# A change to a kernel

A Trainium2 kernel in raw Bass. Each change is traced through the code before it is run; then its result is given, and at the end why.

## The inputs

From the reference program:

~~~python
D_MODEL = 1024
BATCH = 1
SEQ = 256
DEPTH = 1
GRID_W = 64
CTX_LEN = 256
N_MIXERS = 4
N_MOD = 6
EPS = 1e-6
FFN_HIDDEN = -(-8 * D_MODEL // (3 * 256)) * 256
GLA_HEADS = 4
GLA_QK = D_MODEL // 2
GLA_VD = D_MODEL
GLA_DK = GLA_QK // GLA_HEADS
GLA_DV = GLA_VD // GLA_HEADS
GLA_RANK = 16
GLA_GATE_NORM = 16.0
GLA_CHUNK = 64
GLA_IN = 2 * GLA_QK + GLA_VD + D_MODEL + 2 * GLA_RANK
HY_SHORT = 3
HY_BANDS = 16
HY_EMB = 1 + 2 * HY_BANDS
HY_FILTER_DIM = 64
HY_DECAY_TARGET = 1e-2
HY_FAST_DECAY = 0.3
HY_SLOW_DECAY = 1.5
ML_HEADS = 4
ML_INNER = 2 * D_MODEL
ML_DH = ML_INNER // ML_HEADS
ML_BLOCK = 4
ML_NBLOCKS = ML_INNER // ML_BLOCK
ML_CONV = 3
ML_CHUNK = 64
S5_GROUP = 16
S5_GROUPS = D_MODEL // S5_GROUP
S5_STATE = 64
S5_DT_MIN = 1e-3
S5_DT_MAX = 1e-1
N_GLA = (DEPTH + 3) // N_MIXERS
N_HY = (DEPTH + 2) // N_MIXERS
N_ML = (DEPTH + 1) // N_MIXERS
N_S5 = DEPTH // N_MIXERS
DEPTH_2 = 2
HEAD_DIM = 64
ROPE_THETA = 10000.0
RMS_EPS = 1e-6
QBLK = 128
NEG_INF = -1e30
def setup_inputs(seed=0):
    out = dict(first_inputs(seed))
    for name, value in second_inputs(seed + 1).items():
        if name != "x":
            out[name + "_2"] = value
    return out
def setup_inputs(seed=0):
    import zlib
    import numpy as np
    out = dict(_drawn_inputs(seed))
    spreads = {}
    factors = {'gla_norm_g': 5.087, 'ev_q_norm_2': 7.09, 'ev_kv_norm_2': 3.753}
    for name, (base, spread) in spreads.items():
        noise = np.random.default_rng([zlib.crc32(name.encode()), seed]).standard_normal(out[name].shape)
        drawn = base * np.exp(spread * noise) if base else spread * noise
        out[name] = jnp.asarray(drawn.astype(out[name].dtype))
    for name, factor in factors.items():
        out[name] = (out[name] * factor).astype(out[name].dtype)
    return out
~~~

## The kernel

This version passes the check below. Parts that the changes do not touch are left out, as marked.

~~~python
from contextlib import ExitStack
import numpy as np
import concourse.bass as bass
from concourse import mybir
ACT = mybir.ActivationFunctionType
ALU = mybir.AluOpType
F32 = mybir.dt.float32
F32R = mybir.dt.float32r
BF16 = mybir.dt.bfloat16
U32 = mybir.dt.uint32
AX = mybir.AxisListType.X
P = 128
SEQ = 256
NT = SEQ // P
D = 1024
KD = D // P
EPS = 1e-6
GRID = 64
GH, GDK, GDV, RANK, CHUNK = 4, 128, 256, 16, 64
GLA_QK, GLA_V = GH * GDK, GH * GDV
GATE_NORM = 16.0
FF = 2816
FFC = FF // P
# ... lines 24 to 26 left out
NA_H, MLA_H, OD_H = 8, 8, 16
NOPE, ROPE, QR, KVR = 64, 32, 256, 128
MQ = NOPE + ROPE
DFF = 4 * D
MLP_RING = 4
MLP_LOOPS = DFF // 256 // MLP_RING
OD_PAIRS = OD_H // 2
RPB = NA_H * 15 * 31
NEG = -1e30
C_ID, C_GM, C_NM, C_MR, C_OM, C_OR, C_PM = 0, 128, 384, 896, 1024, 2048, 2304
C_ALL = 2816
VA_C, VA_CC, VA_NG, VA_MB, VA_QN, VA_KN, VA_BG, VA_N = 0, 8, 16, 48, 96, 98, 99, 107
# ... lines 39 to 80 left out
def program(nc, a, out):
    with ExitStack() as ctx:
# ... lines 83 to 86 left out
        bank = [ctx.enter_context(nc.psum_tensor(f"bank{i}", [P, 512], F32)) for i in range(8)]
# ... lines 88 to 91 left out
        def over(name, where, at, words):
            return nc.alloc_sbuf_tensor_at(name, [P, words], F32R, offset=areas[where] + 4 * at)
        pool = area("weight_pool", POOL)
        work = area("work", 21504)
        hTs = area("hT", 4096)
        res = sb("residual", [P, NT, D])
        normed = area("normed", NT * D)
        xn = normed[:, :].rearrange("p (t d) -> p t d", t=NT)
# ... lines 100 to 106 left out
        gnrow = sb("gnrow", [P, GDV])
        stat = sb("stat", [P, 192])
        zero = sb("zero", [P, 512], BF16)
# ... lines 110 to 113 left out
        skew = nc.dram_tensor("bias_copies", (GRID, RPB), F32).ap()
# ... lines 115 to 171 left out
        act_a = view(work, 16384, 2, 512)
        act_s = view(work, 19456, 2, 512)
        hT2 = [view(over(f"hT_{w}", "hT", 2048 * i, 2048), 0, KD, SEQ) for i, w in enumerate(("high", "low"))]
        mid2 = [view(over(f"hidden_{w}", "work", 17408 + 1024 * i, 1024), 0, 2, 512) for i, w in enumerate(("high", "low"))]
        ffU = [[over(f"ffn_up{j}_{w}", "work", at + 2048 * i, 2048) for i, w in enumerate(("high", "low"))]
# ... lines 177 to 187 stand in the diff
        EV_CHUNKS = ((15616, 18432), (0, 15424), (2048, 18432), (4096, 15424), (6144, 18432), (8192, 0))
        evW = [[over(f"ev_w{i}_high", "work" if i < 5 else "normed", hi, SLOT), over(f"ev_w{i}_low", "weight_pool", lo, SLOT)] for i, (lo, hi) in enumerate(EV_CHUNKS)]
# ... lines 190 to 209 left out
        raw = view(work, 6144, 2, 256)
        odT = view(work, 12800, KD, SEQ)
        frow = consts[:, C_OM:C_OM + D]
        na_mask = view(consts, C_NM, NT, SEQ)
        mrope = view(consts, C_MR, NT, 2, ROPE)
        omask = view(consts, C_OM, NT, 512)
# ... lines 216 to 229 stand in the diff
            od_ps od_raw od_v rot_ready qkT_ps qkT_out out_ready
            w_used out_used act_chain dve_chain""".split()
        s = {n: sem(n) for n in names}
# ... lines 233 to 235 left out
        def plan(key, at, parts, free, ring=None):
            e = Load()
            size = sum(int(np.prod(sh)) for _, sh, _ in parts)
            assert at + size <= POOL, key
            e.at, e.size, e.parts, e.free = at, size, parts, free
            name = ring or f"w_{key}"
            if parts[0][2] is not None:
                if name not in landed:
                    landed[name] = [sem(name), 0]
                landed[name][1] += 16 * len(parts)
                e.sem, e.value = landed[name][0], landed[name][1]
            e.after = {}
            for b in loads:
                if b.at < at + size and at < b.at + b.size:
                    e.after[b.free[0]] = max(b.free[1], e.after.get(b.free[0], 0))
            loads.append(e)
            return e
        def pv(e, i=0):
            off, sh, _ = e.parts[i]
# ... lines 255 to 257 left out
        gout = a["gla_w_out"][0].rearrange("(k p) n -> p k n", p=P)
# ... lines 259 to 264 left out
        odin = a["od_w_in_2"][0].rearrange("(k p) (g j m c) -> p k g j m c", p=P, g=3, j=3, c=P)
        odo = a["od_w_o_2"][0].rearrange("(k p) n -> p k n", p=P)
        w1v = a["mlp_w1_2"].rearrange("l (k p) (s c) -> l p k s c", p=P, c=256)
        w2v = a["mlp_w2_2"].rearrange("l (s f p) n -> l p s f n", p=P, f=2)
        L = {}
# ... lines 270 to 292 left out
        for i in (8, 9):
            for half in range(2):
                L["mod", i, half] = plan(f"mod{i}_{half}", 4096 * (i - 8) + 2048 * half,
                                         [(0, (4, 512), mod_v[:, 4 * half:4 * half + 4, i, :])], ("mod_rows", i + 1),
# ... lines 297 to 303 stand in the diff
        for f in range(FFC):
            if f == 2:
                for half in range(2):
                    L["mod", 11, half] = plan(f"mod11_{half}", 8192 + 2048 * half,
                                              [(0, (4, 512), mod_v[:, 4 * half:4 * half + 4, 11, :])], ("mod_rows", 12),
                                              ring=f"w_ring{(4, 0)[half]}")
# ... lines 310 to 317 left out
        L["uq"] = plan("ev_uq", 11264, [(0, (2, 768), uq)], ("mq_ps", 4), ring="w_ffn2")
        for i in range(2):
            L["eo", i] = plan(f"ev_out{i}", [8192, 12288][i], [(0, (4, D), evo[:, 4 * i:4 * i + 4, :])], ("out_used", 4 - i),
                              ring=f"w_ffn{i + 3}")
# ... lines 322 to 337 stand in the diff
            def __init__(self, eng, count):
                self.eng, self.count, self.base, self.k = eng, count, 0, 0
            def __call__(self, ins):
                ins.then_inc(self.count, 1)
                self.k += 1
                self.eng.wait_ge(self.count, self.base + self.k)
            def enter(self, i, per):
                self.saved, self.per = self.base + self.k, per
                self.base, self.k = self.saved + i * per, 0
            def leave(self, times):
                assert self.k == self.per, self.k
# ... lines 349 to 361 stand in the diff
        NS = 96
        U_OD = NA_H + MLA_H
        @block.sync
        def _(sp):
            def fetch(e):
                for name, value in e.after.items():
                    sp.wait_ge(s[name], value)
# ... lines 369 to 408 left out
            for t in range(NT):
                for h in range(2):
                    sp.wait_ge(s["out_ready"], 2 * t + h + 1)
                    sp.dma_start(out[0, t * P:t * P + P, 512 * h:512 * h + 512], xn[:, t, 512 * h:512 * h + 512]).then_inc(s["stored"], 16)
            sp.wait_ge(s["stored"], 16 * 2 * NT)
        @block.gpsimd
# ... lines 415 to 435 stand in the diff
                    v = rG[:, t, GDV * h:GDV * h + GDV]
                    g.tensor_tensor(v, v, gnrow[:, :], ALU.mult).then_inc(s["gr_ready"], 1)
            for k in range(6):
                g.wait_ge(s["go_hi"], k + 1)
# ... lines 440 to 446 stand in the diff
            g.wait_ge(s["w_used"], FFC)
            for t in range(NT):
                for hf in range(2):
                    r = 2 * t + hf
                    for rk in range(4):
                        src = bass.AP(skew.tensor, (rk - r + 7) * 31 + 15, [[RPB - 1, GRID], [15 * 31, NA_H], [1, GRID]])
                        g.dma_start(nabias[GRID * hf:GRID * hf + GRID, :, t, GRID * rk:GRID * rk + GRID], src)\
                         .then_inc(s["bias_loaded"], 16)
            g.wait_ge(s["bias_loaded"], 16 * 16)
# ... lines 456 to 463 stand in the diff
            for at, src in [(VA_C, a["c"]), (VA_CC, a["c_ctx"].rearrange("(o n) -> o n", o=1)), (VA_NG, a["norm_g"][0]),
                            (VA_MB, a["mod_b"]), (VA_QN, a["ev_q_norm_2"]), (VA_KN, a["ev_kv_norm_2"]),
                            (VA_BG, a["gla_b_gate"][0])]:
                o, n = src.shape
                act.dma_start(vec_rows(at, o * n // P), src.rearrange("o (r p) -> (o r) p", p=P))\
                   .then_inc(s["c_loaded" if at < VA_NG else "vecs_loaded"], 16)
# ... lines 470 to 484 left out
            def norm_stats(n, src, ready, count, before=None):
                junk = work[:, 0:D] if n < 2 else work[:, 20480:20480 + D]
# ... lines 487 to 493 left out
            def norm_evac(n, dst, gain, shift, order=by_sma, split=False):
                for b in (0, 2):
# ... lines 496 to 501 left out
                    if split:
                        for k in (2 * b, 2 * b + 1):
                            src = turned_bank(n, b)[:, 256 * (k - 2 * b):256 * (k - 2 * b) + 256]
                            ins = act.activation(by_sma(hT2[0][:, k, :]), order(src), ACT.Identity, scale=gain(k),
                                                 bias=shift(k) if shift else 0.0)
                        ins.then_inc(s["hT_hi"], 1)
# ... lines 508 to 514 stand in the diff
                    act.wait_ge(s["xT_ps"], 4 * n + i + 1)
                    for k in (2 * b, 2 * b + 1):
# ... lines 517 to 519 left out
            def high(dst, e, off, landed_at, done):
                act.wait_ge(e.sem, landed_at)
                act.activation(dst[:, :], pool[:, e.at + off:e.at + off + dst.shape[1]], ACT.Copy).then_inc(s[done], 1)
# ... lines 523 to 685 left out
            for k in range(2):
                act.activation(cT[:, k, :], bank[4][:, 256 * k:256 * k + 256], ACT.Copy,
                               scale=vecA[:, VA_QN + k:VA_QN + k + 1]).then_inc(s["cT_act"], 1)
# ... lines 689 to 714 left out
            def ev_exp(u):
# ... lines 716 to 718 left out
                for h in range(2):
                    half = slice(256 * h, 256 * h + 256)
                    src, scale = (bank[EV_SCORE[u % 4]][:, half], MQ ** -0.5) if u < MLA_H else (score[:, u % 2, half], 1.0)
# ... lines 722 to 729 left out
            for q in range(U_OD // 2 + 1):
# ... lines 731 to 733 left out
                    if q:
                        ev_turned(u - 2)
# ... lines 736 to 765 stand in the diff
                for j in range(MLP_RING):
                    step(MLP_LOOPS - 1, j, j + 2 < MLP_RING, j + 1 < MLP_RING)
            mlp(0)
# ... lines 769 to 776 stand in the diff
            act.activation(stat[:, NS + 32:NS + 34], stat[:, NS + 30:NS + 32], ACT.Sqrt, bias=eps, scale=1.0 / D).then_inc(s["std_ready"], 1)
            def od_values(m, par, g, t):
                act.wait_ge(s["od_ps"], 6 * m + (2 * g + t + 1))
# ... lines 780 to 785 left out
            def od_turned(m, par, g):
                act.wait_ge(s["qkT_ps"], 3 * m + (g + 1))
                act.activation(qkT[:, par, g, :], bank[2][:, :], ACT.Copy).then_inc(s["qkT_out"], 1)
            def od_col(par, j):
                return lambda _: rsum[:, 32 + 4 * par + j:33 + 4 * par + j]
            def od_pair(m, n, pm, pn):
                u = None if n is None else 4 * n + U_OD
                if m is not None:
# ... lines 794 to 802 stand in the diff
                if m is not None:
                    od_values(m, pm, 0, 1)
                    od_high(m, pm, 2, ("od_ps", 6 * m + 2))
# ... lines 806 to 833 left out
            act.wait_ge(s["pv_ps"], PV0 + 2 * OD_PAIRS)
            mlp_first(1)
            raw_square(6, 0, 9)
            raw_high(6, lambda k: vecB[:, VB_MLP + 8 + k:VB_MLP + 9 + k])
# ... lines 838 to 843 stand in the diff
            chain = Chain(dve, s["dve_chain"])
            dve.memset(stat[:, 90:91], EPS).then_inc(s["dve_init"], 1)
            dve.wait_ge(s["vec_ps"], 1)
            dve.tensor_copy(vecA[:, 0:VA_NG], bank[4][:, 0:VA_NG]).then_inc(s["vec_cols"], 1)
            def norm_scale(n, src, dst, before=None):
                at = NS + 6 * n
                for t in range(NT if before else 0):
                    before(t)
                for t in range(NT):
                    dve.wait_ge(s["std_ready"], STD_AT[n] + t + 1)
                    chain(dve.reciprocal(stat[:, at + 4 + t:at + 5 + t], stat[:, at + 2 + t:at + 3 + t]))
                    if n > 1 and t == 0:
                        dve.wait_ge(s["xT_ps"], 4 * n)
                    if n == 7:
                        for h in range(2):
                            half = slice(512 * h, 512 * h + 512)
                            dve.scalar_tensor_tensor(out=dst[:, t, half], in0=src[:, t, half], scalar=stat[:, at + 4 + t:at + 5 + t],
                                                     in1=frow[:, half], op0=ALU.mult, op1=ALU.mult).then_inc(s["out_ready"], 1)
                    else:
                        dve.tensor_scalar(dst[:, t, :], src[:, t, :], stat[:, at + 4 + t:at + 5 + t], None, ALU.mult)\
                           .then_inc(s["xn_ready"], 1)
            def norm_evac(n, dst, gain, shift, order=by_sma, split=False):
                for b in (1, 3):
                    dve.wait_ge(s["xT_ps"], 4 * n + b + 1)
                    for high in ((False, True) if split else (False,)):
                        for k in (2 * b, 2 * b + 1):
                            src, to = turned_bank(n, b)[:, 256 * (k - 2 * b):256 * (k - 2 * b) + 256], hT2[0][:, k, :] if high else dst(k)
# ... lines 871 to 882 left out
            def low(dst, whole, high, done):
                dve.tensor_tensor(dst, whole, high.bitcast(F32), ALU.subtract).then_inc(s[done], 1)
            def low_weights(pair, e, off, hi, count, done):
                dve.wait_ge(s[hi], count)
                low(pair[1][:, :], pool[:, e.at + off:e.at + off + pair[1].shape[1]], pair[0][:, :], done)
# ... lines 888 to 893 left out
                dve.tensor_tensor(cols, cols, bias, ALU.add).then_inc(s["mod_cols"], 1)
# ... lines 895 to 899 left out
            dve.tensor_copy(vecA[:, VA_NG:VA_N], bank[6][:, 0:VA_N - VA_NG]).then_inc(s["vec_cols"], 1)
            dve.wait_ge(s["vec_ps"], 3)
            dve.tensor_copy(vecB[:, :], bank[7][:, 0:VB_N]).then_inc(s["vec_cols"], 1)
# ... lines 903 to 1102 left out
            def split_hidden(j, n, product):
                whole, hi, lo = act_s[:, j % 2, 0:n], mid2[0][:, j % 2, 0:n], mid2[1][:, j % 2, 0:n]
                chain(dve.tensor_tensor(whole, *product, ALU.mult))
                chain(dve.tensor_copy(hi, whole))
                low(lo, whole, hi, "ff_mid")
# ... lines 1108 to 1150 left out
            dve.tensor_copy(rrow, bank[3][:, 0:256]).then_inc(s["row_out"], 1)
# ... lines 1152 to 1157 left out
                dve.tensor_tensor(a0, src, cos, ALU.mult).then_inc(s["dve_chain"], 1)
# ... lines 1159 to 1211 left out
            def neg_max(u, j, src, halves, scale, addend):
                dve.wait_ge(s["s_ps"], u + 1)
                v = bank[3 + j % 2][:, :].rearrange("p (a k) -> p a k", a=halves)
                dst = stat[:, 48 + 2 * (j % 4):48 + 2 * (j % 4) + halves]
# ... lines 1216 to 1224 left out
            def ev_max(u):
                dve.wait_ge(s["s_ps"], u + 1)
                v = bank[EV_SCORE[u % 4]][:, :].rearrange("p (a k) -> p a k", a=2)
                dst = stat[:, 48 + 2 * (u % 4):50 + 2 * (u % 4)]
# ... lines 1229 to 1246 left out
                dve.tensor_copy(oT[:, (p + 4) % 8, :], bank[EV_OUT[p % 2]][:, 0:SEQ]).then_inc(s["o_out"], 1)
# ... lines 1248 to 1258 left out
            def inverse_mean(n):
                at = NS + 6 * n
                dve.wait_ge(s["mean_ready"], 2 * (n - 3) + 2)
# ... lines 1262 to 1301 stand in the diff
                for j in range(MLP_RING):
                    step(MLP_LOOPS - 1, j, j + 2 < MLP_RING, j + 1 < MLP_RING)
            mlp(0)
            def od_low(m, par, g):
# ... lines 1306 to 1312 stand in the diff
            def od_rotate(m, par, g, t):
                dve.wait_ge(s["od_raw"], 6 * m + (2 * g + t + 1))
# ... lines 1315 to 1328 left out
            def od_out(n):
                dve.wait_ge(s["pv_ps"], 2 * n + (PV0 + 2))
                dve.tensor_copy(dilated(odT[:, n, :]), by_sma(bank[7][:, 0:SEQ])).then_inc(s["o_out"], 1)
# ... lines 1332 to 1366 left out
            for t in range(NT):
                update(4, t)
# ... lines 1369 to 1376 stand in the diff
            def landed_wait(e):
                pe.wait_ge(e.sem, e.value)
            pe.wait_ge(s["c_loaded"], 16 * 2)
            pe.wait_ge(s["consts_loaded"], 16)
            pe.transpose(bank[4][:, 0:VA_NG], hTs[0:VA_NG, 0:P], ident[0:VA_NG, 0:VA_NG]).then_inc(s["vec_ps"], 1)
# ... lines 1382 to 1392 left out
            def turn_raw(n, order=None):
                for t in range(NT):
                    pe.wait_ge(s["res_ready"], 2 * (n - 2) + t + 1)
                    for b in RAW_ORDER:
                        for k in (2 * b, 2 * b + 1):
                            to = turned_bank(n, b)[:, 256 * (k - 2 * b):256 * (k - 2 * b) + 256]
# ... lines 1399 to 1580 left out
            def split_mm(out_, left, right, start, stop, running=False):
                flag = {"skip_group_check": True} if running or not (start or stop) else {}
                mm(out_, left[0], right[0], start=start, stop=False, **flag)
                mm(out_, left[0], right[1], start=False, stop=False, **flag)
                return mm(out_, left[1], right[0], start=False, stop=stop, **flag)
            def both(pair, pick):
                return [pick(x) for x in pair]
# ... lines 1588 to 1604 left out
            for b in range(4):
                for k in range(4, KD):
                    ins = out_part(k, b)
                if b == 1:
                    ins.then_inc(s["y_half"], 1)
            ins.then_inc(s["out_used"], 1)
            mod_slice(10)
            mod_slice(11)
            mod_turn(10)
# ... lines 1614 to 1621 stand in the diff
                pe.wait_ge(s["loU_ready"], f + 1)
                if not isinstance(f, int) or f >= 2:
                    pe.wait_ge(s["ff_mid"], f - 1)
# ... lines 1625 to 1815 left out
            pe.wait_ge(s["o_out"], 7)
            ev_out(1, 4, 4).then_inc(s["out_used"], 1)
# ... lines 1818 to 1855 stand in the diff
            def od_proj(m, par, g, t):
                if t == 0:
# ... lines 1858 to 1866 left out
                ins.then_inc(s["od_ps"], 1)
            def od_place():
                pe.wait_ge(s["root_ready"], 2)
                for tile in range(NT):
# ... lines 1871 to 1877 stand in the diff
                    pe.wait_ge(s["qkT_out"], 3 * m + g)
                for j in range(2):
# ... lines 1880 to 1908 left out
            def od_out(t, k0, kn):
# ... lines 1910 to 1986 left out
def kernel(**inputs):
# ... lines 1988 to 1999 left out
    args["consts"] = nc.dram_tensor("in_consts_dram", table.shape, F32, kind="ExternalInput").ap()
# ... lines 2001 to 2004 left out
~~~

## The check

Each version is built for the chip and then run in the instruction-level simulator with its race detector on. The run must end, and the outputs must be finite and agree with the reference within bounds. A version can fail by a data race, a semaphore race, a deadlock, NaN or inf, wrong values, a read of memory that it has not written, or a refusal by the build. The simulator fills memory that was never written with NaN and refuses most reads of bytes that still belong to an earlier tile. The race detector takes semaphore waits and drains, with what follows from them, as order. Queue order serves between TensorE's matmuls and transposes, except in the row-tile case below; on another engine it does not order a compute instruction's write after an earlier compute instruction's read, whatever the distance. It also counts as data races, when nothing orders them, two engines on one PSUM bank and 32-partition quadrant, reads included; two matmuls from different row tiles of one tiling mode into one bank and quadrant; and two Pool instructions in which different Q7 cores both read or both write the same 16 partitions, the cores being counted from each operand's start partition. A wait on an engine's compute instruction covers its earlier compute instructions. Most reads of SBUF or PSUM bytes last written under another tensor's name are refused, padding included.

## Change 1, to the kernel above

~~~diff
--- before.py
+++ after.py
@@ -177,11 +177,20 @@
                for j, at in enumerate((0, 10240))]
         ffD = [[over(f"ffn_down{j}_{w}", "work", at + 4096 + 1024 * i, 1024) for i, w in enumerate(("high", "low"))]
                for j, at in enumerate((0, 10240))]
-        mlU = [[over(f"mlp_up{j}_{w}", "work", 8192 * j + 2048 * i, 2048) for i, w in enumerate(("high", "low"))] for j in range(2)]
-        mlD = [[over(f"mlp_down{j}_{w}", "work", 8192 * j + 4096 + 2048 * i, 2048) for i, w in enumerate(("high", "low"))]
-               for j in range(2)]
+        upH = [over(f"mlp_up{j}_high", "work", 2048 * j, 2048) for j in range(2)]
+        upL = [over(f"mlp_up_slot{j}_low", "weight_pool", 4096 * j, 2048) for j in range(MLP_RING)]
+        DOWN_AT = (4096, 15104)
+        downH = [over(f"mlp_down{j}_high", "work", at, 1536) for j, at in enumerate(DOWN_AT)]
+        downL = [over(f"mlp_down_slot{j}_low", "weight_pool", 4096 * j + 2560, 1536) for j in range(MLP_RING)]
+        mixedH = [over(f"mlp_sums{j}_high", "work", at + 1536, 2048) for j, at in enumerate(DOWN_AT)]
+        mixedL = [over(f"mlp_sums{j}_low", "work", at + 3584, 2048) for j, at in enumerate(DOWN_AT)]
+        mixed = [work[:, at + 3584:at + 5632] for at in DOWN_AT]
+        sqr2 = [[over(f"squares{j}_{w}", "work", at + 896 * i, 896) for j, at in enumerate((9728, 12800))] for i, w in enumerate(("high", "low"))]
+        squares = work[:, 11520:12544]
+        positive = work[:, 14592:15104]
+        ends = [work[:, at:at + 512] for at in (4096, 4608, 5120, 5632, 0, 512)]
         odW = [[over(f"od_w{j}_{w}", where, at + 3072 * i, 3072) for i, w in enumerate(("high", "low"))]
-               for j, (where, at) in enumerate((("weight_pool", 9216), ("work", 6656)))]
+               for j, (where, at) in enumerate((("weight_pool", 0), ("work", 6656)))]
         evC = [[over(f"ev_c{i}_{w}", where, at + step * i, 1664) for w, where, at, step in (("high", "work", 8192, 2048), ("low", "weight_pool", 12288, 1664))]
                for i in range(2)]
         QK_BANK = (6, 7, 2, 3, 6, 7, 6, 7)
@@ -216,14 +225,14 @@
         orope = view(consts, C_OR, NT, 2, HD)
         place = view(consts, C_PM, NT, SEQ)
         gmask = consts[:, C_GM:C_GM + 2 * P].bitcast(U32).rearrange("p (z i) -> p z i", z=2)
-        names = """c_loaded vecs_loaded consts_loaded x_loaded ctx_loaded small_loaded gain_loaded gate_w_loaded table_copied bias_loaded final_loaded stored
-            pool_zeroed zero_ready silc_zeroed dve_init vec_ps vec_cols silu_done mod_rows mod_loaded mod_copied mod_turned mod_cols eff_ready
-            std_ready mean_ready root_ready row_ps row_out ev_hi ev_lo place_ps place_ready xn_ready xT_ps hT_act hT_dve
+        names = """c_loaded vecs_loaded consts_loaded x_loaded ctx_loaded small_loaded gate_w_loaded tables_copied bias_loaded stored
+            pool_zeroed silc_zeroed dve_init vec_ps vec_cols silu_done mod_rows mod_loaded mod_copied mod_turned mod_cols eff_ready
+            std_ready mean_ready root_ready row_ps row_out ev_hi ev_lo xn_ready xT_ps hT_act hT_dve
             glr_ps glr_ready gate_ps gate_in gate_ln gate_sum exp_b decay_ready d_ready exp_d kd_ready ke_ready
             gla_hT_hi gla_hT_lo gla_hi gla_lo half_used proj_ps proj_out silu_r gr_ready keT_ps keT_act keT_dve sT_ps sT_ready upd_ps state_ready inter_ps o_ps o_sq o_sum o_std og_ready
             go_hi go_lo go_lo_dve ogT_ps ogT_hi ogT_lo rows_out rows_in y_half y_square y_gated y_std res_ready
             hiU_ready loU_ready hiD_ready loD_ready od_hi od_lo hT_hi hT_lo
-            ff_ps ff_act ff_mid
+            ff_ps ff_act ff_mid sums_ready squares_whole squares_high seven_ps seven_out seven_sum seven_rest
             c_ps c_std c_ready cT_ps cT_act cT_dve kpe_ready qk_ps qk_dve vn_ps vn_act vn_dve
             mk_ps mk_out mv_ps mv_out mq_ps mq_rot mqT_ps mqT_out bias_ready
             s_ps max_ready prob_ready prob_scaled pT_ps pT_ready pv_ps o_out
@@ -297,7 +306,7 @@
                                          ring=f"w_ring{2 * (i - 8) + half}")
         plan("gla_split", 10240, [(0, (8192,), None)], ("proj_ps", 20))
         for i in range(2):
-            L["go", i] = plan(f"gla_out{i}", [8192, 12288][i], [(0, (4, D), gout[:, 4 * i:4 * i + 4, :])], ("out_used", i + 1))
+            L["go", i] = plan(f"gla_out{i}", [8192, 12288][i], [(0, (4, D), gout[:, 4 * i:4 * i + 4, :])], ("out_used", i + 1), ring=f"w_mlp{i}")
         plan("gla_out_high", 16384, [(0, (2048,), None)], ("out_used", 2))
         FB = 3072
         L["ffn"] = []
@@ -322,16 +331,16 @@
         def plan_mlp(l):
             L["mlp", l] = []
             for st in range(MLP_RING * MLP_LOOPS):
-                L["mlp", l].append(plan(f"mlp{l}_{st}", 4096 * ((st + 2 * l) % MLP_RING),
+                L["mlp", l].append(plan(f"mlp{l}_{st}", 4096 * (st % MLP_RING),
                                         [(0, (KD, 256), w1v[l][:, :, st, :]), (2048, (2, D), w2v[l][:, st, :, :])],
-                                        ("loD_ready", FFC + 16 * l + st + 1),
+                                        ("w_used", FFC + 16 * l + st + 1),
                                         ring=f"w_mlp{st % MLP_RING}"))
         plan_mlp(0)
-        L["od"] = [plan(f"od{g}", 3072 * g, [(1024 * j, (KD, P), odin[:, :, g, j, m, :]) for j in range(3)],
+        L["od"] = [plan(f"od{g}", 6144 + 3072 * g, [(1024 * j, (KD, P), odin[:, :, g, j, m, :]) for j in range(3)],
                         ("od_lo", 3 * m + g + 1), ring=f"w_od{g}") for m in range(OD_PAIRS) for g in range(3)]
-        plan("od_split", 9216, [(0, (6144,), None)], ("od_ps", 6 * OD_PAIRS))
+        plan("od_split", 0, [(0, (6144,), None)], ("od_ps", 6 * OD_PAIRS))
         for i in range(2):
-            L["oo", i] = plan(f"od_out{i}", [0, 4096][i], [(0, (4, D), odo[:, 4 * i:4 * i + 4, :])], ("out_used", i + 5),
+            L["oo", i] = plan(f"od_out{i}", [8192, 12288][i], [(0, (4, D), odo[:, 4 * i:4 * i + 4, :])], ("out_used", i + 5),
                               ring=f"w_ring{i}")
         plan_mlp(1)
         class Chain:
@@ -349,13 +358,16 @@
                 self.base, self.k = self.saved + times * self.per, 0
         EV_SCORE, EV_OUT, PV0 = (0, 1, 3, 4), (2, 7), NA_H
         def turned_bank(n, b):
-            return bank[4 * n + b] if n < 2 else bank[(5, 4, 7, 6)[b]]
+            return bank[4 * n + b] if n < 2 else bank[{4: (6, 7, 4, 5), 5: (1, 0, 3, 2), 6: (6, 7, 4, 5)}.get(n, (5, 4, 7, 6))[b]]
         K_ORDER = (2, 3, 0, 1, 6, 7, 4, 5)
         RAW_ORDER = (1, 0, 3, 2)
         RAW_HI = {3: 2, 4: 6, 5: 10, 6: 14}
         STD_AT = {0: 0, 1: 2, 2: 4, 7: 8}
         def y_done(n):
-            return (s["w_used"], FFC + 16 * (n // 2)) if n % 2 else (s["out_used"], n + 2)
+            return (s["w_used"], FFC) if n == 1 else (s["out_used"], n + 2)
+        SEVEN = (("down", 0, 0), ("mixed", 2, 5), ("mixed", 1, 3), ("mixed", 3, 1), ("mixed", 0, 4), ("down", 2, 2), ("down", 1, 6))
+        def seven_scale(n, t):
+            return stat[:, 96 + 6 * (n + 1) + 4 + t:96 + 6 * (n + 1) + 5 + t]
         def lat_chunk(z, j):
             return j if z == 0 else 3 - j
         block = ctx.enter_context(nc.Block())
@@ -415,21 +427,21 @@
         def _(g):
             g.memset(silc[:, :, :], 0.0).then_inc(s["silc_zeroed"], 1)
             g.memset(wgate, 0.0).then_inc(s["pool_zeroed"], 1)
-            g.memset(zero[:, :], 0.0).then_inc(s["zero_ready"], 1)
+            g.memset(zero[:, :], 0.0).then_inc(s["pool_zeroed"], 1)
             g.wait_ge(s["pool_zeroed"], 1)
             for z in range(2):
                 for copy in range(4):
                     lo = 2 * RANK * copy + RANK * z
                     g.dma_start(wgate[lo:lo + RANK, GLA_QK * z:GLA_QK * z + GLA_QK], a["gla_w_gate"][0, z])\
                      .then_inc(s["gate_w_loaded"], 16)
-            g.dma_start(gnrow[:, :], a["gla_norm_g"][0].partition_broadcast(P)).then_inc(s["gain_loaded"], 16)
-            g.dma_start(skew, a["ev_rpb_2"].rearrange("o h r c -> o (h r c)").to_broadcast([GRID, RPB])).then_inc(s["table_copied"], 16)
+            g.dma_start(gnrow[:, :], a["gla_norm_g"][0].partition_broadcast(P)).then_inc(s["tables_copied"], 16)
+            g.dma_start(skew, a["ev_rpb_2"].rearrange("o h r c -> o (h r c)").to_broadcast([GRID, RPB])).then_inc(s["tables_copied"], 16)
             def gate_rows(n):
                 g.wait_ge(s["eff_ready"], 3 + 2 * n)
                 g.dma_start(gates[n].rearrange("(k p) -> p k", p=P), eff[:, 3 + n, :], allow_slow_non_contiguous=True).then_inc(s["rows_out"], 16)
                 g.wait_ge(s["rows_out"], 16 * n + 16)
                 g.dma_start(rows[:, n, :], gates[n].partition_broadcast(P)).then_inc(s["rows_in"], 16)
-            g.wait_ge(s["gain_loaded"], 16)
+            g.wait_ge(s["tables_copied"], 32)
             g.wait_ge(s["silu_r"], 4)
             for t in range(NT):
                 for h in range(GH):
@@ -440,7 +452,6 @@
                 e = L["go", k // 4]
                 g.tensor_tensor(goL[k][:, :], pool[:, e.at + D * (k % 4):e.at + D * (k % 4) + D], goH[k][:, :].bitcast(F32), ALU.subtract)\
                  .then_inc(s["go_lo"], 1)
-            g.wait_ge(s["table_copied"], 16)
             g.wait_ge(s["o_ps"], 1)
             gate_rows(0)
             gate_rows(1)
@@ -456,8 +467,39 @@
             g.wait_ge(s["consts_loaded"], 32)
             for h in range(NA_H):
                 g.tensor_tensor(nabias[:, h], nabias[:, h], na_mask, ALU.add).then_inc(s["bias_ready"], 1)
+            def mlp_sums(l, r, j):
+                e, per = L["mlp", l][j % MLP_RING], 16 * 2
+                raw, dst = pool[:, e.at + 2048:e.at + 4096], mixed[j % 2]
+                g.wait_ge(e.sem, r * per + (e.value + per * (j // MLP_RING)))
+                g.tensor_tensor(dst[:, 0:1024].rearrange("p (a c) -> p a c", a=2), raw[:, 0:512].unsqueeze(1).to_broadcast([P, 2, 512]),
+                                raw[:, 512:1536].rearrange("p (a c) -> p a c", a=2), ALU.subtract).then_inc(s["sums_ready"], 1)
+                g.wait_ge(s["sums_ready"], r * 16 + (64 * l + 4 * j + 1))
+                g.tensor_tensor(dst[:, 1024:1536], dst[:, 512:1024], raw[:, 512:1024], ALU.subtract).then_inc(s["sums_ready"], 1)
+                g.wait_ge(s["sums_ready"], r * 16 + (64 * l + 4 * j + 2))
+                g.tensor_tensor(dst[:, 1536:2048], dst[:, 1024:1536], raw[:, 1536:2048], ALU.add).then_inc(s["sums_ready"], 1)
+                g.wait_ge(s["sums_ready"], r * 16 + (64 * l + 4 * j + 3))
+                g.wait_ge(s["hiD_ready"], r * 8 + (FFC + 32 * l + 2 * j + 1))
+                g.tensor_tensor(downL[j % MLP_RING][:, :], raw[:, 512:2048], downH[j % 2][:, :].bitcast(F32), ALU.subtract).then_inc(s["sums_ready"], 1)
+            def mlp(l):
+                mlp_sums(l, 0, 0)
+                with g.Fori(0, MLP_LOOPS - 1) as i:
+                    for j in range(MLP_RING):
+                        g.wait_ge(s["w_used"], i * MLP_RING + (FFC + 16 * l + j))
+                        mlp_sums(l, i, j + 1)
+                for j in range(MLP_RING - 1):
+                    g.wait_ge(s["w_used"], (MLP_LOOPS - 1) * MLP_RING + (FFC + 16 * l + j))
+                    mlp_sums(l, MLP_LOOPS - 1, j + 1)
+                n, right = 3 + 2 * l, [res[:, 1, 0:512], res[:, 1, 512:1024]]
+                for i, (h, op) in enumerate(((1, ALU.add), (0, ALU.add), (0, ALU.subtract))):
+                    g.wait_ge(s["seven_out"], 4 * l + i + 2)
+                    if i == 2:
+                        g.wait_ge(s["seven_rest"], 3 * l + 2)
+                    g.tensor_tensor(right[h], right[h], ends[3 + i], op).then_inc(s["seven_rest"], 1)
+            g.wait_ge(s["o_out"], 8)
+            mlp(0)
             g.wait_ge(s["o_out"], 8 + OD_PAIRS)
-            g.dma_start(frow, a["norm_final_2"].partition_broadcast(P)).then_inc(s["final_loaded"], 16)
+            g.dma_start(frow, a["norm_final_2"].partition_broadcast(P)).then_inc(s["bias_loaded"], 16)
+            mlp(1)
         @block.scalar
         def _(act):
             chain = Chain(act, s["act_chain"])
@@ -508,7 +550,8 @@
             def raw_square(n, t, count):
                 act.wait_ge(s["res_ready"], count)
                 at = NS + 6 * n + t
-                act.activation(work[:, 20480:20480 + D], res[:, t, :], ACT.Square, accum_out=stat[:, at:at + 1]).then_inc(s["mean_ready"], 1)
+                junk = work[:, 20480:20480 + D] if n == 3 else xn[:, 0, :]
+                act.activation(junk, res[:, t, :], ACT.Square, accum_out=stat[:, at:at + 1]).then_inc(s["mean_ready"], 1)
                 act.wait_ge(s["mean_ready"], 2 * (n - 3) + t + 1)
             def raw_high(n, gain):
                 for i, b in enumerate(RAW_ORDER):
@@ -736,30 +779,52 @@
                 if q == 0:
                     act.wait_ge(s["vn_ps"], 2)
                     act.activation(vN[:, 1, :], bank[7][:, :], ACT.Copy, scale=stat[:, NS + 23:NS + 24]).then_inc(s["vn_act"], 1)
+            def mlp_high(l, r, j):
+                e, per = L["mlp", l][j % MLP_RING], 16 * 2
+                return e, r * per + (e.value + per * (j // MLP_RING))
+            def down_high(l, r, j):
+                e, landed_at = mlp_high(l, r, j)
+                high(downH[j % 2], e, 2560, landed_at, "hiD_ready")
+            def up_high(l, r, j):
+                e, landed_at = mlp_high(l, r, j)
+                high(upH[j % 2], e, 0, landed_at, "hiU_ready")
+            def mixed_high(l, r, j):
+                act.wait_ge(s["sums_ready"], r * 16 + (64 * l + 4 * j + 3))
+                act.activation(mixedH[j % 2][:, :], mixed[j % 2], ACT.Copy).then_inc(s["hiD_ready"], 1)
             def mlp_first(l):
-                e = L["mlp", l]
-                high(mlU[0][0], e[0], 0, e[0].value, "hiU_ready")
-                high(mlD[0][0], e[0], 2048, e[0].value, "hiD_ready")
-                high(mlU[1][0], e[1], 0, e[1].value, "hiU_ready")
+                up_high(l, 0, 0)
+                down_high(l, 0, 0)
+                up_high(l, 0, 1)
+                mixed_high(l, 0, 0)
+            def seven_out(l):
+                scale = seven_scale(3 + 2 * l, 1)
+                act.wait_ge(s["seven_ps"], 6 * l + 1)
+                act.activation(ends[0], bank[0][:, :], ACT.Copy).then_inc(s["seven_out"], 1)
+                act.activation(ends[3], bank[0][:, :], ACT.Copy, scale=scale).then_inc(s["seven_out"], 1)
+                act.wait_ge(s["seven_sum"], l + 1)
+                act.activation(ends[4], ends[1], ACT.Copy, scale=scale).then_inc(s["seven_out"], 1)
+                act.wait_ge(s["seven_ps"], 6 * l + 5)
+                act.activation(ends[5], bank[4][:, :], ACT.Copy, scale=scale).then_inc(s["seven_out"], 1)
             act.wait_ge(s["o_out"], 8)
             mlp_first(0)
             raw_square(4, 0, 5)
             raw_high(4, lambda k: vecB[:, VB_MLP + k:VB_MLP + k + 1])
             raw_square(4, 1, 6)
             def mlp(l):
-                first, per = L["mlp", l], 16 * 2
                 def step(r, j, n_up, n_down):
                     st = r * MLP_RING + (FFC + 16 * l + j)
                     act.wait_ge(s["ff_ps"], st + 1)
-                    act.wait_ge(s["ff_mid"], st - 1)
-                    act.activation(act_a[:, j % 2, :], bank[4 + j % 2][:, :], ACT.Relu).then_inc(s["ff_act"], 1)
-                    if n_up:
-                        e = first[(j + 2) % MLP_RING]
-                        high(mlU[j % 2][0], e, 0, r * per + (e.value + per * ((j + 2) // MLP_RING)), "hiU_ready")
+                    act.activation(positive, bank[7][:, :], ACT.Relu).then_inc(s["ff_act"], 1)
+                    act.wait_ge(s["squares_whole"], r * MLP_RING + (16 * l + j + 1))
+                    act.wait_ge(s["w_used"], st - 1)
+                    act.activation(sqr2[0][j % 2][:, :], squares[:, P:1024], ACT.Copy).then_inc(s["squares_high"], 1)
                     if n_down:
                         act.wait_ge(s["w_used"], st)
-                        e = first[(j + 1) % MLP_RING]
-                        high(mlD[(j + 1) % 2][0], e, 2048, r * per + (e.value + per * ((j + 1) // MLP_RING)), "hiD_ready")
+                        down_high(l, r, j + 1)
+                    if n_up:
+                        up_high(l, r, j + 2)
+                    if n_down:
+                        mixed_high(l, r, j + 1)
                 with act.Fori(0, MLP_LOOPS - 1) as i:
                     for j in range(MLP_RING):
                         step(i, j, True, True)
@@ -769,8 +834,9 @@
             def od_high(m, par, g, free):
                 act.wait_ge(s[free[0]], free[1])
                 high(odW[(3 * par + g) % 2][0], L["od"][g], 0, 48 * m + 48, "od_hi")
-            od_high(0, 0, 0, ("loD_ready", FFC + 16))
+            od_high(0, 0, 0, ("w_used", FFC + 14))
             act.activation(stat[:, 92:93], eps, ACT.Sqrt)
+            seven_out(0)
             raw_square(5, 0, 7)
             raw_high(5, lambda k: vecB[:, VB_MIX + 8 + k:VB_MIX + 9 + k])
             raw_square(5, 1, 8)
@@ -794,9 +860,9 @@
                     od_high(m, pm, 1, ("w_used", FFC + 16) if isinstance(m, int) and m == 0 else ("od_ps", 6 * m))
                     if n is None:
                         act.activation(stat[:, 92:93], eps, ACT.Exp)
-                        act.wait_ge(s["place_ps"], 1)
-                        act.activation(stat[:, 93:95], bank[3][:, 0:2], ACT.Copy).then_inc(s["place_ready"], 1)
-                        act.wait_ge(s["place_ready"], 1)
+                        act.wait_ge(s["row_ps"], 2)
+                        act.activation(stat[:, 93:95], bank[3][:, 0:2], ACT.Copy).then_inc(s["row_out"], 1)
+                        act.wait_ge(s["row_out"], 2)
                     od_values(m, pm, 0, 0)
                 if n is not None:
                     od_turned(n, pn, 2)
@@ -838,6 +904,7 @@
             raw_square(6, 1, 10)
             mlp(1)
             act.activation(stat[:, 92:93], eps, ACT.Sqrt)
+            seven_out(1)
             norm_stats(7, res, s["res_ready"], 12)
         @block.vector
         def _(dve):
@@ -1262,40 +1329,78 @@
                 chain(dve.tensor_scalar(stat[:, at + 2:at + 4], stat[:, at:at + 2], 1.0 / D, EPS, ALU.mult, ALU.add))
                 chain(dve.reciprocal(stat[:, at + 4:at + 6], stat[:, at + 2:at + 4]))
             def update(n, t):
-                dve.wait_ge(*((s["y_half"], n + 1) if t == 0 else y_done(n)))
+                dve.wait_ge(*((s["y_half"], 2 + n // 2) if t == 0 else y_done(n)))
                 for h in range(2):
                     v = res[:, t, 512 * h:512 * h + 512]
-                    if n % 2:
-                        at = NS + 6 * (n + 1) + 4 + t
-                        ins = dve.scalar_tensor_tensor(out=v, in0=bank[2 * t + h][:, :], scalar=stat[:, at:at + 1], in1=v,
-                                                       op0=ALU.mult, op1=ALU.add)
-                    else:
-                        ins = dve.tensor_tensor(v, v, bank[2 * t + h][:, :], ALU.add)
+                    ins = dve.tensor_tensor(v, v, bank[2 * t + h][:, :], ALU.add)
                 ins.then_inc(s["res_ready"], 1)
                 dve.wait_ge(s["res_ready"], 2 * n + t + 1)
+            def seven_update(l, t):
+                n = 3 + 2 * l
+                left, right = res[:, t, 0:512], res[:, t, 512:1024]
+                def add(to, part):
+                    return dve.scalar_tensor_tensor(out=to, in0=part, scalar=seven_scale(n, t), in1=to, op0=ALU.mult, op1=ALU.add)
+                def landed_product(i):
+                    dve.wait_ge(*((s["seven_ps"], 6 * l + i) if i < 7 else (s["w_used"], FFC + 16 * l + 16)))
+                if t == 0:
+                    dve.wait_ge(s["seven_out"], 4 * l + 1)
+                    landed_product(2)
+                    dve.tensor_tensor(ends[1], bank[1][:, :], ends[0], ALU.add).then_inc(s["seven_sum"], 1)
+                    dve.wait_ge(s["seven_sum"], l + 1)
+                    landed_product(3)
+                    chain(dve.tensor_tensor(ends[2], bank[2][:, :], ends[1], ALU.subtract))
+                    add(right, ends[2]).then_inc(s["dve_chain"], 1)
+                    add(left, ends[2]).then_inc(s["dve_chain"], 1)
+                    chain.k += 2
+                    landed_product(4)
+                    dve.wait_ge(s["dve_chain"], chain.base + chain.k - 1)
+                    add(right, bank[3][:, :])
+                    landed_product(5)
+                    dve.wait_ge(s["dve_chain"], chain.base + chain.k)
+                    ins = add(left, bank[4][:, :])
+                else:
+                    landed_product(6)
+                    dve.wait_ge(s["seven_rest"], 3 * l + 3)
+                    add(right, bank[5][:, :])
+                    landed_product(7)
+                    ins = add(left, bank[6][:, :])
+                ins.then_inc(s["res_ready"], 1)
+                dve.wait_ge(s["res_ready"], 2 * n + t + 1)
+            def up_low(l, r, j):
+                e = L["mlp", l][j % MLP_RING]
+                dve.wait_ge(s["hiU_ready"], r * MLP_RING + (FFC + 16 * l + j + 1))
+                low(upL[j % MLP_RING][:, :], pool[:, e.at:e.at + 2048], upH[j % 2][:, :], "loU_ready")
+            def mixed_low(l, r, j):
+                dve.wait_ge(s["hiD_ready"], r * 8 + (FFC + 32 * l + 2 * j + 2))
+                low(mixedL[j % 2][:, :], mixed[j % 2], mixedH[j % 2][:, :], "loD_ready")
             def mlp_first(l):
-                e, n = L["mlp", l], FFC + 16 * l
-                low_weights(mlU[0], e[0], 0, "hiU_ready", n + 1, "loU_ready")
-                low_weights(mlD[0], e[0], 2048, "hiD_ready", n + 1, "loD_ready")
-                low_weights(mlU[1], e[1], 0, "hiU_ready", n + 2, "loU_ready")
+                up_low(l, 0, 0)
+                up_low(l, 0, 1)
+                mixed_low(l, 0, 0)
             mlp_first(0)
             for t in range(NT):
                 update(2, t)
             raw_low(4, lambda k: vecB[:, VB_MLP + k:VB_MLP + k + 1])
             inverse_mean(4)
             def mlp(l):
-                first = L["mlp", l]
                 def step(r, j, n_up, n_down):
                     st = r * MLP_RING + (FFC + 16 * l + j)
                     dve.wait_ge(s["ff_act"], st + 1)
-                    dve.wait_ge(s["w_used"], st - 1)
-                    split_hidden(j, 512, (act_a[:, j % 2, :], act_a[:, j % 2, :]))
+                    dve.wait_ge(s["ff_mid"], st)
+                    chain(dve.tensor_tensor(squares[:, 0:512], positive, positive, ALU.mult))
+                    chain(dve.tensor_tensor(squares[:, 512:768].rearrange("p (a c) -> p a c", a=2), squares[:, 128:384].rearrange("p (a c) -> p a c", a=2),
+                                            squares[:, 0:128].unsqueeze(1).to_broadcast([P, 2, P]), ALU.add))
+                    chain(dve.tensor_tensor(squares[:, 768:896], squares[:, 640:768], squares[:, 128:256], ALU.add))
+                    dve.tensor_tensor(squares[:, 896:1024], squares[:, 768:896], squares[:, 384:512], ALU.add).then_inc(s["squares_whole"], 1)
+                    dve.wait_ge(s["squares_whole"], r * MLP_RING + (16 * l + j + 1))
+                    dve.wait_ge(s["squares_high"], r * MLP_RING + (16 * l + j + 1))
+                    low(sqr2[1][j % 2][:, :], squares[:, P:1024], sqr2[0][j % 2][:, :], "ff_mid")
                     if n_up:
-                        low_weights(mlU[j % 2], first[(j + 2) % MLP_RING], 0, "hiU_ready", st + 3, "loU_ready")
+                        up_low(l, r, j + 2)
                     if n_down:
-                        low_weights(mlD[(j + 1) % 2], first[(j + 1) % MLP_RING], 2048, "hiD_ready", st + 2, "loD_ready")
+                        mixed_low(l, r, j + 1)
                 with dve.Fori(0, MLP_LOOPS - 1) as i:
-                    chain.enter(i, 2 * MLP_RING)
+                    chain.enter(i, 3 * MLP_RING)
                     for j in range(MLP_RING):
                         step(i, j, True, True)
                 chain.leave(MLP_LOOPS - 1)
@@ -1306,7 +1411,7 @@
                 low_weights(odW[(3 * par + g) % 2], L["od"][g], 0, "od_hi", 3 * m + (g + 1), "od_lo")
             od_low(0, 0, 0)
             for t in range(NT):
-                update(3, t)
+                seven_update(0, t)
             raw_low(5, lambda k: vecB[:, VB_MIX + 8 + k:VB_MIX + 9 + k])
             dve.wait_ge(s["std_ready"], 8)
             dve.reciprocal(stat[:, NS + 34:NS + 36], stat[:, NS + 32:NS + 34]).then_inc(s["root_ready"], 1)
@@ -1369,8 +1474,8 @@
             raw_low(6, lambda k: vecB[:, VB_MLP + 8 + k:VB_MLP + 9 + k])
             inverse_mean(6)
             mlp(1)
-            dve.wait_ge(s["final_loaded"], 16)
-            norm_scale(7, res, xn, before=lambda t: update(5, t))
+            dve.wait_ge(s["bias_loaded"], 16 * 17)
+            norm_scale(7, res, xn, before=lambda t: seven_update(1, t))
         @block.tensor
         def _(pe):
             mm = pe.matmul
@@ -1614,8 +1719,8 @@
             mod_turn(11)
             pe.wait_ge(s["mod_cols"], 12)
             turn_tokens(2, xn)
-            def zero_banks():
-                for b in range(4):
+            def zero_banks(which=range(4)):
+                for b in which:
                     mm(bank[b][:, :], zero[:, 0:P], zero[:, :], start=True, stop=False, skip_group_check=True)
             zero_banks()
             def ffn_up(f, j):
@@ -1818,38 +1923,39 @@
             ev_out(0, 2, 2).then_inc(s["y_half"], 1)
             ev_out(1, 0, 4).then_inc(s["out_used"], 1)
             def mlp(l):
-                def up(st, j):
-                    pe.wait_ge(s["loU_ready"], st + 1)
-                    pe.wait_ge(s["ff_mid"], st - 1)
+                def up(r, j):
+                    pe.wait_ge(s["loU_ready"], r * MLP_RING + (FFC + 16 * l + j + 1))
+                    pe.wait_ge(s["ff_act"], r * MLP_RING + (FFC + 16 * l + j))
                     for f in range(2):
                         for n, k in enumerate(K_ORDER):
                             if n % 2 == 0 and f == 0:
                                 pe.wait_ge(s["hT_lo"], 8 + 8 * l + n // 2 + 1)
-                            ins = split_mm(bank[4 + j % 2][:, 256 * f:256 * f + 256],
-                                           both(mlU[j % 2], lambda x: x[:, 256 * k + P * f:256 * k + P * f + P]),
+                            ins = split_mm(bank[7][:, 256 * f:256 * f + 256],
+                                           both((upH[j % 2], upL[j % MLP_RING]), lambda x: x[:, 256 * k + P * f:256 * k + P * f + P]),
                                            both(hT2, lambda x: x[:, k, :]), n == 0, n == KD - 1)
                     ins.then_inc(s["ff_ps"], 1)
-                def down(st, j, last=False):
-                    pe.wait_ge(s["ff_mid"], st + 1)
-                    pe.wait_ge(s["loD_ready"], st + 1)
-                    for t in range(NT):
-                        for f, b in ((0, 2 * t), (0, 2 * t + 1), (1, 2 * t), (1, 2 * t + 1)):
-                            at = D * f + 512 * (b % 2)
-                            ins = split_mm(bank[b][:, :], both(mid2, lambda x: x[:, j % 2, 256 * f + P * (b // 2):256 * f + P * (b // 2) + P]),
-                                           both(mlD[j % 2], lambda x: x[:, at:at + 512]), False, last and f == 1, running=True)
-                        if last and t == 0:
-                            ins.then_inc(s["y_half"], 1)
+                def down(r, j, last=False):
+                    pe.wait_ge(s["ff_mid"], r * MLP_RING + (FFC + 16 * l + j + 1))
+                    pe.wait_ge(s["loD_ready"], r * MLP_RING + (FFC + 16 * l + j + 1))
+                    pe.wait_ge(s["sums_ready"], r * 16 + (64 * l + 4 * j + 4))
+                    halves = {"down": (downH[j % 2], downL[j % MLP_RING]), "mixed": (mixedH[j % 2], mixedL[j % 2])}
+                    for b, (which, i, left) in enumerate(SEVEN):
+                        ins = split_mm(bank[b][:, :], both((sqr2[0][j % 2], sqr2[1][j % 2]), lambda x: x[:, P * left:P * left + P]),
+                                       both(halves[which], lambda x: x[:, 512 * i:512 * i + 512]), False, last, running=True)
+                        if last and b < 6:
+                            ins.then_inc(s["seven_ps"], 1)
                     ins.then_inc(s["w_used"], 1)
                 zero_banks()
-                def round_of(st, last=False):
+                up(0, 0)
+                zero_banks((4, 5, 6))
+                with pe.Fori(0, MLP_LOOPS - 1) as i:
                     for j in range(MLP_RING):
-                        up(st + j, j)
-                        if j:
-                            down(st + (j - 1), j - 1)
-                    down(st + (MLP_RING - 1), MLP_RING - 1, last)
-                with pe.Fori(0, MLP_LOOPS - 1) as i:
-                    round_of(i * MLP_RING + (FFC + 16 * l))
-                round_of((MLP_LOOPS - 1) * MLP_RING + (FFC + 16 * l), last=True)
+                        up(i, j + 1)
+                        down(i, j)
+                for j in range(MLP_RING):
+                    if j + 1 < MLP_RING:
+                        up(MLP_LOOPS - 1, j + 1)
+                    down(MLP_LOOPS - 1, j, j == MLP_RING - 1)
             turn_raw(4)
             mlp(0)
             turn_raw(5, lambda v: v.rearrange("p (s m a) -> p a m s", s=4, m=4))
@@ -1871,7 +1977,7 @@
                     for t in range(NT):
                         ins = mm(bank[3][:, tile:tile + 1], place[:, t, P * tile:P * tile + P], stat[:, NS + 34 + t:NS + 35 + t],
                                  start=(t == 0), stop=(t == 1))
-                ins.then_inc(s["place_ps"], 1)
+                ins.then_inc(s["row_ps"], 1)
             def od_turn(m, par, g):
                 pe.wait_ge(s["rot_ready"], 6 * m + (2 * g + 2))
                 if not isinstance(m, int) or m or g:
~~~

### Trace

1. Hunks in order.
 - Overlays: `upH`, `upL`, `downH`, `downL`, `mixedH`, `mixedL`, `mixed`, `sqr2`, `squares`, `positive` and `ends` replace `mlU`/`mlD`; `odW[0]` moves to pool word 0.
 - Semaphores: `gain_loaded`, `table_copied`, `zero_ready`, `place_ps`, `place_ready` and `final_loaded` are merged into others; `sums_ready`, `squares_*` and `seven_*` are new.
 - Plans: `gla_out` rings, mlp slots freed by `w_used`, od loads at 6144 and up, od_out at 8192/12288.
 - `turned_bank` maps n=4, 5, 6 to new banks; `y_done`, `SEVEN` and `seven_scale` change.
 - Pool: `mlp_sums` and additions into `res[:,1]`.
 - ACT: `raw_square` junk, mlp steps, `seven_out`.
 - DVE: `seven_update`, `up_low`, `mixed_low`, squares.
 - PE: bank 7 for up, banks 0 to 6 for down, pipelined loop.

2. Work map in words: upH 0–4096, downH0 4096–5632, mixedH0 5632–7680, mixed0/mixedL0 7680–9728, sqr2 slot 0 9728–11520, squares 11520–12544, sqr2 slot 1 12800–14592, positive 14592–15104, downH1 15104–16640, mixedH1 16640–18688, mixed1/mixedL1 18688–20736. Nothing overlaps and the end is below 21504. `ends` uses 4096–6144 and 0–1024, dead after stage 14; PE's first `seven_ps` covers stage 14.

3. Algebra. With A the squared hidden blocks and B the raw blocks, the mixed blocks are B11−B12, B11−B21, B11−B12−B21 and that plus B22. The seven left blocks are A21, A12, A22, A11+A21, A11+A12, A11+A12+A21 and the sum of all.
 Bank products: P0=A21·B12, P1=(A11+A12+A21)(B11−B12−B21), P2=(A11+A21)(B11−B21), P3=A12·(B11−B12−B21+B22), P4=(A11+A12)(B11−B12), P5=A22·B22, P6=(sum)·B21.
 `ends[2]` = P2−P1−P0 = A11B12−A12B11+A12B12+A12B21. Adding P3 gives A11B12+A12B22; adding P4 gives A11B11+A12B21. For tile 1, P0+P5 is the right half and P0+P1−P4+P6 = A21B11+A22B21 the left. Values are correct.

4. Merged semaphores. `tables_copied` is awaited at its full 32. `bias_loaded` reaches 256, awaited by Pool before the frow DMA, then 272 = 16·17. `row_ps` 2 comes after PE waits `root_ready` 2, which DVE posts after its `row_out` 1, so ACT's `row_out` 2 follows. The two `pool_zeroed` increments are both Pool's, in order. No race here.

5. Step counts. Per stage: `sums_ready` 4, `hiD_ready` 2 (down then mixed), the others 1; per round of four: 16, 8, 4. These are the printed multipliers.
 Stage 0: Pool makes mixed0 (sums 1–3), waits `hiD_ready` FFC+1, then writes downL0 (sums 4). ACT's `mixed_high` waits sums 3 and DVE's `mixed_low` waits hiD FFC+2.
 Middle trip, i=1, j=0: Pool writes stage 5 into slot 1 after `w_used` FFC+4, so stage 3 is done. Last trip: `mlp_sums(l, 3, 3)` waits FFC+14, so stage 13 is done.
 ACT's stage 1 `down_high` comes in step 0 after `ff_ps`; Pool's wait for hiD FFC+3 follows its three sums, while ACT's `mixed_high` needs only the third. No cycle.

6. Squares. ACT rewrites `positive` after the previous step's `squares_whole`. `sqr2` is rewritten after `w_used` st−1, which means stage j−2 is done; DVE's low half follows ACT by `squares_high`. DVE overwrites `squares` after `ff_mid` st, and ACT's read was awaited by `squares_high`. Three chained calls per step match `chain.enter(i, 3 * MLP_RING)`.

7. In-place names. `upL` and `downL` are written over raw bytes and `mixedL` over `mixed`, after their readers, and PE reads them by those names. Refills free on `w_used`, after PE's read. The sync loop issuing later rounds is left out; nothing is concluded from it. Pool writes `mixed[1]` right after `o_out` 8; whether something live sits at 18688–20736 then depends on left-out views.

8. od staging. `odW[0]` takes pool 0–6144, mlp slots 0 and 1, whose last stages are 12 and 13. ACT waits `("w_used", FFC + 14)`, which covers both.

9. PSUM in mlp. `up(0)` writes bank 7 after `hT_lo` for pair (2,3), the pair that n=4 turns into bank 7. `zero_banks((4, 5, 6))` comes after all `hT_lo`. `up(j+1)` waits `ff_act`, so ACT's Relu has left bank 7. Closed.

10. PSUM after mlp(0). Readers of bank 0: ACT's `act.activation(ends[0], bank[0][:, :], ACT.Copy)` posts `seven_out` 1, and `act.activation(ends[3], bank[0][:, :], ACT.Copy, scale=scale)` posts `seven_out` 2. The next PE work is `turn_raw(5, ...)`. With t=0 it waits `res_ready` 2·3+1 = 7. RAW_ORDER begins with b=1, and `turned_bank(5, 1)` in (1, 0, 3, 2) is bank 0. Is the second ACT read ordered before that write?

11. `res_ready` 7 is posted by `seven_update(0, 0)`. Its waits are `seven_out` 1, `seven_ps` 2 to 5, its own `seven_sum` and the chain. `seven_out` 1 covers only the first copy; a wait covers earlier instructions, never a later one. `seven_out` 2 is awaited by Pool (`4 * l + i + 2`, i=0), whose `seven_rest` reaches DVE only in the t=1 branch, `dve.wait_ge(s["seven_rest"], 3 * l + 3)`, giving `res_ready` 8. PE needs only 7 for its first write to bank 0.

12. Another path? The third ACT copy waits `seven_sum`, but nothing in the t=0 branch waits for that copy. ACT's `raw_square(5, 0, 7)` comes later on ACT, and PE's printed wait does not name its semaphore. The tail of `turn_raw` is left out, but it is unchanged and cannot name the new `seven_out`. The old map put n=5 on banks 4 to 7, so the hazard is new.
 The Trainium skill's PSUM page says an engine pair touching the same bank and quadrant at once, with a TensorE write against a ScalarE read, raises a collision. Both accesses span all partitions of bank 0. In practice DVE's several ops probably leave ACT time to finish, but the detector asks for order.

13. Other seven reads: bank 4's ACT read and DVE's reads of banks 5 and 6 are outside n=5's banks; DVE's reads of banks 1 to 3 precede `res_ready` 7. After mlp(1), no turn follows. Pool's adds into `res[:, 1]` are ordered by `seven_rest`.

14. Weighing: the arithmetic, counts and loop order hold. The unordered pair on bank 0, ACT's scaled copy to `ends[3]` against the first transpose of `turn_raw(5)`, does not depend on schedule for a detector working by semaphore order. The forecast is a data race on a PSUM bank.

Verdict before the run: it fails with a data race (chance of passing: 14 in 100).

### Result

The version failed with a data race.

~~~text
PsumBankConflict: PSUM bank conflict (core 0): DVE READ(bank4) and the earlier Activation READ(bank4) both use PSUM bank 4, partitions 0-31, and nothing orders them: the earlier instruction is Activation instruction #383 and engine DVE is only synchronized with Activation instructions through #380.
Prior Instruction I-1981 : ACT Activation wait:S[seven_ps]>=5 out=[dt.float32@work_set+512:[[21504, 128], [1, 512]]] in=[dt.float32@bank4_set:[[512, 128], [1, 512]], 0, dt.float32@stat_set+125:[[192, 128], [1, 1]], 0] func=ActivationFunctionType.Copy  update:S[seven_out]++1
Current Instruction I-3685 : DVE TensorScalarPtr wait:S[dve_chain]>=182 out=[dt.float32@residual_set:[[2048, 128], [1, 512]]] in=[dt.float32@bank4_set:[[512, 128], [1, 512]], dt.float32@stat_set+124:[[192, 128], [1, 1]], dt.float32@residual_set:[[2048, 128], [1, 512]]] op0=AluOpType.mult reverse0=False op1=AluOpType.add reverse1=False apply_transpose=False is_tensor_scalar_addr=False is_scalar_tensor_tensor=True is_tensor_tensor_scan=False negate_second_output=False  update:S[res_ready]++1
~~~

## Trying a fix

The message names two reads of PSUM bank 4, partitions 0-31. Activation's is `act.activation(ends[5], bank[4][:, :], ACT.Copy, scale=scale)`, the fourth `seven_out` increment. DVE's is `ins = add(left, bank[4][:, :])` in `seven_update(0, 0)`. Both wait for `seven_ps` 5, which orders them after PE only. DVE has waited for `seven_out` 1, hence synchronization through #380 against the read at #383. The change gave the fifth product these two readers. With both reads kept as they are, a repair must put one read after the other. Waiting for `seven_out` `4 * l + 4` before DVE's read also places both bank 0 copies before `res_ready` 7, closing the separate hazard of steps 10 to 12. A wait on ACT's side would leave that hazard open.

~~~diff
--- before.py
+++ after.py
@@ -1358,4 +1358,5 @@
                     landed_product(5)
                     dve.wait_ge(s["dve_chain"], chain.base + chain.k)
+                    dve.wait_ge(s["seven_out"], 4 * l + 4)
                     ins = add(left, bank[4][:, :])
                 else:
~~~

All four ACT copies of a layer now precede DVE's bank 4 read and the `res_ready` increment that releases `turn_raw(5)`. ACT's fourth copy needs `seven_sum` `l + 1` and `seven_ps` `6 * l + 5`; DVE posts the former before the new wait, so no cycle arises. Four copies per layer give the count. No memory or semaphore is added. The main risk is a later hidden fault in the moved od staging, the `xn` junk or `mlp(1)`, which touch left-out views. Chance of passing: 72 in 100.

The patched version passed the check.

The run confirms the patch in the simulator; the patched version was not run on a chip. The patch cures the bank 4 conflict with one wait. It holds DVE's last tile-0 addition, and with it `res_ready` 7, until ACT's second, third and fourth copies are done, and `landed_product(5)` just before is now implied. That it also closes the bank 0 pair follows from the printed lines; no run tested that pair alone.

## Why change 1 failed

The rule comes from the check: two engines on one PSUM bank and 32-partition quadrant need order, reads included. Before the change DVE's `update(3, t)` was the only printed reader of the down products, and `turn_raw(5)` wrote banks 4 to 7, away from them.

A chip would be exposed too: the Trainium skill's PSUM page measured ScalarE-read with VectorE-read collisions on trn2, with wrong data. This kernel on a chip: not run.

The trace in hindsight. The forecast was right that a data race on a PSUM bank would stop the version, but it rested on another pair: ACT's copy to `ends[3]` against TensorE's first transpose into bank 0. The message reports bank 4. Steps 10 to 12 found the shared root, DVE holding only `seven_out` 1 at `res_ready` 7. The bank 0 pair is likely a second fault, not run to a message, with the tail of `turn_raw` left out.

Step 13 compared "bank 4's ACT read" only with the next transposes and never with DVE's read of bank 4. Step 7 is inexact in one detail: right after `o_out` 8 Pool calls `mlp_sums(l, 0, 0)`, which writes `mixed[0]` at 7680–9728, and `mixed[1]` follows only after Pool's wait for `hiD_ready` FFC+1. The patched version bears out, in the simulator, the algebra and counts of steps 3 and 5, and it met no fault at step 7's open doubt about left-out views.

To carry over. When a change gives a PSUM bank and 32-partition quadrant two readers on different engines, check that waits, direct or through other instructions, put one read after the other; a shared wait on the matmul that filled the bank does not order them.
